# A change to a kernel

A Trainium2 kernel in raw Bass. Each change is traced through the code before it is run; then its result is given, and at the end why.

## The inputs

From the reference program:

~~~python
D_MODEL = 1024
BATCH = 1
SEQ = 256
DEPTH = 1
GRID_W = 64
CTX_LEN = 256
EPS = 1e-6
N_MOD = 6
SGU_WIDTH = 1024
SGU_CHUNK = 128
SGU_GROUPS = 8
SGU_GROUP_DIM = SGU_WIDTH // SGU_GROUPS
GLA_HEADS = 4
GLA_KEY_DIM = D_MODEL // 2
GLA_VAL_DIM = D_MODEL
GLA_HEAD_K = GLA_KEY_DIM // GLA_HEADS
GLA_HEAD_V = GLA_VAL_DIM // GLA_HEADS
GLA_RANK = 16
GLA_GATE_NORMALIZER = 16.0
GLA_CHUNK = 64
D_FF = 2816
CONV_K = 3
IN_SPLITS = (SGU_WIDTH, SGU_WIDTH, GLA_KEY_DIM, GLA_VAL_DIM, D_MODEL, D_MODEL, GLA_KEY_DIM, GLA_VAL_DIM, 2 * GLA_RANK)
D_IN = sum(IN_SPLITS)
OFF_KVG = sum(IN_SPLITS[:6])
DEPTH_2 = 2
N_MIXERS = 2
N_META = 16
GDN_HEADS = 8
GDN_HEAD_DIM = 128
GDN_WIDTH = GDN_HEADS * GDN_HEAD_DIM
GDN_CONV = 4
CHUNK = 64
META_PAD = (-N_META) % CHUNK
SC_WIDTH = D_MODEL
SC_CONV = 3
FFN_CONV = 3
N_LAYERS_A = (DEPTH_2 + 1) // 2
N_LAYERS_B = DEPTH_2 // 2
ALPHA = (2.0 * DEPTH_2) ** 0.25
BETA_INIT = (8.0 * DEPTH_2) ** -0.25
LN_EPS = 1e-5
RMS_EPS = 1e-6
L2_EPS = 1e-6
def setup_inputs(seed=0):
    out = dict(first_inputs(seed))
    for name, value in second_inputs(seed + 1).items():
        if name != "x":
            out[name + "_2"] = value
    return out
def setup_inputs(seed=0):
    import zlib
    import numpy as np
    out = dict(_drawn_inputs(seed))
    spreads = {}
    factors = {'c_ctx': 3.712,
     'b_ada': 4.296,
     'sgu_ln_g': 7.745,
     'sgu_ln_b': 64.0,
     'sgu_b': 3.903,
     'gla_b2': 8.0,
     'gla_norm_g': 4.202,
     'ffn_conv_b': 8.0,
     'a_norm_2': 22.965}
    for name, (base, spread) in spreads.items():
        noise = np.random.default_rng([zlib.crc32(name.encode()), seed]).standard_normal(out[name].shape)
        drawn = base * np.exp(spread * noise) if base else spread * noise
        out[name] = __import__('jax').numpy.asarray(drawn.astype(out[name].dtype))
    for name, factor in factors.items():
        out[name] = (out[name] * factor).astype(out[name].dtype)
    return out
~~~

## The kernel

This version passes the check below. Parts that the changes do not touch are left out, as marked.

~~~python
from contextlib import ExitStack
import numpy as np
import concourse.bass as bass
from concourse import mybir
F32 = mybir.dt.float32
F32R = mybir.dt.float32r
I32 = mybir.dt.int32
ALU = mybir.AluOpType
ACT = mybir.ActivationFunctionType
ds = bass.ds
P = 128
D = 1024
KD = D // P
N1 = 256
META = 16
N2 = META + N1
FF = 2816
KF = FF // P
# ... lines 19 to 24 left out
SLOTS = 4
UB = 8
CHUNKS = [(0, 16), (16, 128), (144, 128)]
# ... lines 28 to 43 left out
UNIT0, TILE0 = {}, {}
_u = _t = 0
for _name, _tiles, _units in LINEARS:
    UNIT0[_name], TILE0[_name] = _u, _t
# ... lines 48 to 56 left out
def bass_two_blocks(nc, a, out):
    ctx = ExitStack()
    with ctx:
        base = nc.sbuf_base + (-nc.sbuf_base) % 64
        where = [base]
        def at(name, shape, offset, dt=F32):
            return nc.alloc_sbuf_tensor_at(name, shape, dt, offset=offset)
# ... lines 64 to 71 left out
        w_hi = sb("w_hi", [P, SLOTS, UB, P], F32R)
        w_lo = sb("w_lo", [P, SLOTS, UB, P], F32R)
# ... lines 74 to 83 left out
        mod = sb("mod", [P, 2, 48])
# ... lines 85 to 88 left out
        gain = sb("gain", [P, 3, KD])
        eps6 = sb("eps6", [P, 2])
        part_sum = sb("part_sum", [P, N2])
# ... lines 92 to 100 left out
        rstd = sb("rstd", [P, 2 * N1])
# ... lines 102 to 104 left out
        sq = sb("sq", [P, KD, N2])
        arena = where[0]
# ... lines 107 to 158 left out
        ucv = at("ucv", [P, KD, N2], arena)
        row_move, row_sq, row_std, row_mean = (at(f"row_{n}", [P, N2], off + 8704 + 1088 * i)
                                               for i, n in enumerate(("move", "sq", "std", "mean")))
        cols = at("cols", [P, 4, 4], off + 8704 + 4352)
# ... lines 163 to 168 stand in the diff
        kr = at("kr", [P, HN, N2], arena)
        sz = at("sz", [P, HN, N2], arena)
        qr = at("qr", [P, HN, N2], arena + 8704)
        ksq = at("ksq", [P, HN, N2], area_s)
# ... lines 173 to 180 left out
        for c in (1, 2):
            o_ = arena + 17408 + 12288 * (c - 1)
            B = {n: at(f"{n}{c}", [P, HN, P], o_ + 4096 * i) for i, n in enumerate(("mt", "tt", "uu"))}
# ... lines 184 to 217 left out
        banks = [ctx.enter_context(nc.psum_tensor(f"bank{i}", [P, 512], F32)) for i in range(8)]
        def sems(names):
            return [sem(n) for n in names.split()]
        landed = [sem(f"landed{i}") for i in range(SLOTS)]
        hi_ready, lo_ready, unit_used, banks_free = sems("hi_ready lo_ready unit_used banks_free")
# ... lines 223 to 232 left out
        part_seq, sum_seq, sum_ready, warm, sq_seq, var_ready, mean_sq = sems("part_seq sum_seq sum_ready warm sq_seq var_ready mean_sq")
# ... lines 234 to 236 left out
        cols_ready, conv_scaled, val_scaled, rows_back, h_scaled = sems(
            "cols_ready conv_scaled val_scaled rows_back h_scaled")
        cx_scaled, v_ready, u_gated, tile_summed = sems("cx_scaled v_ready u_gated tile_summed")
        sq_ready, ms_ready, std_ready, mean_ready, cent_ready, normed = sems(
            "sq_ready ms_ready std_ready mean_ready cent_ready normed")
        split_hi, split_ready = sems("split_hi split_ready")
# ... lines 243 to 262 left out
        og01_ready, og01_hi, og2_ready = sems("og01_ready og01_hi og2_ready")
        stage_done = sem("stage_done")
        taken = {b: sem(f"bank{b}_taken") for b in (0, 1, 4, 5, 6, 7)}
        out_ready, stored = sems("out_ready stored")
# ... lines 267 to 273 stand in the diff
        half0 = (a_hi[:, :, 0:N1], a_lo[:, :, 0:N1])
        half1 = (a_hi[:, :, N1:], a_lo[:, :, N1:])
        def pair_bank(k):
            return banks[4 + k % 4][:, (k // 4) * N1:(k // 4 + 1) * N1]
        COLS0 = {"up1": 0, "b_cx": 2 * KF, "b_b": 2 * KF + 16, "up2": 2 * KF + 24}
# ... lines 279 to 282 left out
        def out_of(name):
            return TILE0[name] + TILES_OF[name] + 4
        GROUP0, GROUPS = UNIT0["w_v"] + SLOTS, 4
        reset = banks[6][:, :]
# ... lines 287 to 292 stand in the diff
            return (pair + 1) * TAPS[i] + (TAPS0[i] + TAPS[i] // 2 - 1)
        def banks_of(pair):
            return 2 * (pair % 4), 2 * (pair % 4) + 1
        def pairs(engine, first, last, step):
# ... lines 297 to 339 left out
        def _(sp):
            def small(dst, src, s):
                sp.dma_start(dst, src).then_inc(s, 16)
            def unit(src, s):
                sp.dma_start(w_raw[:, s], src).then_inc(landed[s], 16)
# ... lines 345 to 348 left out
            for j in range(4):
                if j >= 2:
                    sp.wait_ge(ada_done, j - 1)
                for half in range(2):
                    ks_ = slice(4 * half, 4 * half + 4)
                    sp.dma_start(adab[j % 2][:, ks_], a["w_ada_first"][j][:, ks_]).then_inc(ada_in[j % 2][half], 16)
# ... lines 355 to 366 left out
            def ada_rows(p):
                ring = ADA_RING[p]
                if ring in ADA_RING[:p]:
                    last = max(i for i in range(p) if ADA_RING[i] == ring)
                    sp.wait_ge(row_used, last + 1)
                sp.dma_start(adaw[ring][:], a["w_ada"][p].rearrange("p t d -> p (t d)").rearrange("p (t d) -> p t d", t=2)) \
                    .then_inc(row_in[ring], 16)
            u0 = 0
            for name, parts in STREAMS:
                if parts is None:
                    with sp.Fori(0, 2) as it:
                        for j in range(4):
                            for b, (k0, kn) in enumerate(DOWN_SPLIT):
                                n = 3 * j + b
                                sp.wait_ge(lo_ready, it * 12 + (u0 + n - 3))
                                unit_src = a[name][ds(it * 4 + j, 1), :, k0:k0 + kn] \
                                    .rearrange("o p k m -> (o p) k m")
# ... lines 384 to 389 stand in the diff
                        small(wba[:, :, 0:HN], a["w_ba"][:, :, HN:], gdn_in)
                        small(wba[:, :, 32:], a["w_ba"][:, :, 0:HN], gdn_in)
                        small(sel[:], a["sel"], gdn_in)
                        small(pick[:], a["pick"], gdn_in)
# ... lines 394 to 397 left out
                n = sum(TILES_OF[x_] for x_ in parts)
                first = 0
                if u0 == 0:
                    def slot_units(first_unit, last_unit):
                        for u in range(first_unit, last_unit):
                            sp.wait_ge(lo_ready, u - 3)
                            stream_unit(name, u, u % SLOTS)
                    def group_blocks(g):
                        u = GROUP0 + SLOTS * g
                        for j in range(4):
                            ks_ = slice(2 * j, 2 * j + 2)
                            sp.wait_ge(block_lo, 8 * (g - 1) + 2 * j + 2)
                            sp.dma_start(w_raw[:, :, ks_], a[name][u:u + SLOTS, :, ks_].rearrange("o p k m -> p o k m")) \
                                .then_inc(landed[j], 16)
                    sp.wait_ge(std_ready, 2)
                    sp.wait_ge(ada_done, 3)
# ... lines 414 to 423 left out
                    sp.wait_ge(ada_done, 4)
                    ada_rows(6)
                    sp.wait_ge(w2_clear, 1)
# ... lines 427 to 443 left out
                    sp.wait_ge(kd_ready, 2)
# ... lines 445 to 491 left out
        def _(pe):
# ... lines 493 to 501 left out
            def begin(cols, ops, split, tiles, beside=None):
                for k in range(KD):
                    pe.wait_ge(split_hi, 8 * split + k + 1)
                    for s in range(tiles):
                        tk = cols[s]
                        mm(banks[s][:, tk], w_hi[:, s, k], ops[0][:, k, tk], start=(k == 0), stop=False)
                        mm(banks[s][:, tk], w_lo[:, s, k], ops[0][:, k, tk], start=False, stop=False)
                    pe.wait_ge(split_ready, 8 * split + k + 1)
                    for s in range(tiles):
                        tk = cols[s]
                        ins = mm(banks[s][:, tk], w_hi[:, s, k], ops[1][:, k, tk], start=False, stop=(k == KD - 1))
                        if k == KD - 1:
                            ins.then_inc(unit_used, 1)
                    if beside is not None:
                        beside(k)
            def fill(n):
                for _ in range(n):
                    mm(banks[3][:, 0:P], ident[:], ident[:], start=True, stop=True)
            def lin(name, n, ops, split=None, its=None, tiles=None, beside=None, together=0, first=0):
                u0, t0 = UNIT0[name], TILE0[name]
                if together:
                    pe.wait_ge(lo_ready, u0 + together)
                    pe.wait_ge(banks_free, t0 + together)
                    begin([slice(first, n)] * together, ops, split, together, beside)
                    last = tiles[1] if tiles else SLOTS
                    if together < last:
                        lin(name, n, ops, tiles=(together, last), first=first)
                    if not tiles and its is None:
                        lin(name, n, ops, its=(1, TILES_OF[name] // 4), first=first)
                    return
                def tile(it, s):
                    pe.wait_ge(lo_ready, it * 4 + (u0 + s + 1))
                    pe.wait_ge(banks_free, it * 4 + (t0 + s + 1))
                    m = 0
                    for k in range(KD):
                        if s == 0 and split is not None:
                            pe.wait_ge(split_ready, 8 * split + k + 1)
                        for w_, x_ in ((w_hi, ops[0]), (w_hi, ops[1]), (w_lo, ops[0])):
                            ins = mm(banks[s][:, first:n], w_[:, s, k], x_[:, k, first:n], start=(m == 0), stop=(m == 3 * KD - 1))
                            m += 1
                    ins.then_inc(unit_used, 1)
                if tiles:
                    for t in range(*tiles):
                        tile(t // SLOTS, t % SLOTS)
                    return
                with pe.Fori(*(its or (0, TILES_OF[name] // 4))) as it:
                    for s in range(SLOTS):
                        tile(it, s)
            def up(i, n, ops, split, conv0=0, val0=0, norm=None):
                u0, t0 = UNIT0[f"up{i}"], TILE0[f"up{i}"]
                def tile(bank, s, split=None):
                    m = 0
                    tk = (slice(conv0, n), slice(val0, n))[s % 2]
                    for k in range(KD):
                        if split is not None:
                            pe.wait_ge(split_ready, 8 * split + k + 1)
                        for w_, x_ in ((w_hi, ops[0]), (w_hi, ops[1]), (w_lo, ops[0])):
                            ins = mm(banks[bank][:, tk], w_[:, s, k], x_[:, k, tk], start=(m == 0), stop=(m == 3 * KD - 1))
                            m += 1
                    ins.then_inc(unit_used, 1)
                def pair_of_tiles(pair, p, early=False):
                    conv, val = banks_of(p)
                    s = 2 * (p % 2)
                    pe.wait_ge(lo_ready, pair * 2 + (u0 + 1))
                    if not early:
                        pe.wait_ge(conv_seq, convolved(i, pair - 4))
                    tile(conv, s)
                    pe.wait_ge(lo_ready, pair * 2 + (u0 + 2))
                    if not early:
# ... lines 571 to 584 stand in the diff
                        if t < 6:
                            pe.wait_ge(banks_free, t0 + t - 3)
                        else:
                            pe.wait_ge(std_ready, norm + 1)
                        tile(t, t % SLOTS, split if t == 0 else None)
                        if t == 0:
                            statistics(norm)
                pairs(pe, 4, KF, pair_of_tiles)
            def down(i, n, its=(0, 2), first=0):
                name = f"down{i}"
                u0, t0 = UNIT0[name], TILE0[name]
                with pe.Fori(*its) as it:
                    for j in range(4):
                        pe.wait_ge(banks_free, it * 4 + (t0 + j + 1))
                        m = 0
                        for b, (k0, kn) in enumerate(DOWN_SPLIT):
                            s = (3 * j + b) % 4
                            pe.wait_ge(lo_ready, it * 12 + (u0 + 3 * j + b + 1))
                            for k in range(kn):
                                if j == 0:
                                    pe.wait_ge(g_ready, KF * i + k0 + k + 1)
                                for w_, x_ in ((w_hi, g_hi), (w_hi, g_lo), (w_lo, g_hi)):
                                    ins = mm(banks[j][:, first:n], w_[:, s, k], x_[:, k0 + k, first:n],
                                             start=(m == 0), stop=(m == 3 * KF - 1))
                                    m += 1
                            ins.then_inc(unit_used, 1)
            def claim_tile(i, name, t):
                if t < 4:
                    pe.wait_ge(banks_free, TILE0[name] + t + 1)
                elif t == 7:
                    pe.wait_ge(moved, i - LN0 + 1)
            def down_tiles(j, first, tiles):
                i, name = LN0 + 1, f"down{j}"
                u0 = UNIT0[name]
                for t in tiles:
                    claim_tile(i, name, t)
                    m = 0
                    for b, (k0, kn) in enumerate(DOWN_SPLIT):
                        s = (3 * t + b) % 4
                        pe.wait_ge(lo_ready, u0 + 3 * t + b + 1)
# ... lines 625 to 631 left out
                        ins.then_inc(unit_used, 1)
            def mixer_tiles(i, name, ops, first, tiles, split=None):
                u0 = UNIT0[name]
                for t in tiles:
                    s = t % SLOTS
                    pe.wait_ge(lo_ready, u0 + t + 1)
# ... lines 638 to 656 left out
            def b_cx_tiles():
                u0, t0 = UNIT0["b_cx"], TILE0["b_cx"]
# ... lines 659 to 671 left out
            def b_b_tiles():
                u0, t0 = UNIT0["b_b"], TILE0["b_b"]
# ... lines 674 to 685 left out
            def rms(i):
                pe.wait_ge(part_seq, 9 * (i - RMS_F) + 9)
                mm(banks[5][:, 0:N1], over_d, part_sum[:, 0:N1], start=True, stop=False)
                for t in (3, 7):
                    pe.wait_ge(sq_ready, 8 * i + t + 1)
                    ins = mm(banks[5][:, 0:N1], over_d, sq[:, t, 0:N1], start=False, stop=(t == 7))
                ins.then_inc(ms_ready, 1)
# ... lines 693 to 886 left out
            def output_squares():
                for b in range(2):
                    pe.wait_ge(banks_free, TILE0["oms"] + b + 1)
# ... lines 890 to 906 left out
            lin("w_u", N1, half0, tiles=(0, 1))
            keys(1, (2, 3))
            lin("w_u", N1, half0, tiles=(1, 4))
            states(1)
            lin("w_u", N1, half0, tiles=(4, 8))
            lin("w_r", N1, half0, tiles=(0, 4))
            spatial()
            lin("w_r", N1, half0, tiles=(4, 8))
            outputs()
            lin("w_ga", N1, half0)
            output_squares()
            lin("w_gb", N1, half0)
# ... lines 919 to 927 stand in the diff
                for b in BANKS[name]:
                    if TURN[name, b]:
                        pe.wait_ge(taken[b], TURN[name, b])
            def claimed(name, cols, rows):
                for (heads, dst), b in zip(heads_in(name, cols, rows), BANKS[name]):
# ... lines 933 to 938 left out
            def a_in(first, last):
                lin("a_in", N2, whole2, tiles=(first, last), first=Z0 if first >= 24 else 0)
# ... lines 941 to 945 left out
            def broadcast_g(c):
                c0, cn = CHUNKS[c]
                for heads, dst in claimed(f"g{c}", cn, cn):
                    for i in range(dst.shape[1]):
                        ins = mm(dst[:, i], sel[:, heads.start + i, 0:cn], tok[:, 1, c0:c0 + cn], start=True, stop=True)
                ins.then_inc(stage_done, 1)
            def products(name, c, src):
                c0, cn = CHUNKS[c]
# ... lines 954 to 959 left out
            def by_token(name, c, src):
                c0, cn = CHUNKS[c]
# ... lines 962 to 1243 left out
        def _(act):
# ... lines 1245 to 1249 left out
            def fn(out_, in_, f, **kw):
                return nc.scalar.activation(out_, in_, f, **kw)
            def round_unit(u, s):
                act.wait_ge(landed[s], u * 4 + 16 - 4 * s)
                fn(w_hi[:, s], w_raw[:, s], ACT.Copy).then_inc(hi_ready, 1)
            def lin(name, evac, its=None, after=None):
                u0 = UNIT0[name]
                with act.Fori(*(its or (0, TILES_OF[name] // 4))) as it:
                    for s in range(SLOTS):
                        act.wait_ge(unit_used, it * 4 + (u0 + s + 1))
                        if evac is not None:
                            evac(it * 4 + s, s)
                        round_unit(it * 4 + (u0 + s + 4), s)
                        if after is not None:
                            after(it * 4 + s)
# ... lines 1265 to 1282 left out
            def split(i, dst, src, ready, count, shift=None, first=0):
                for k in range(KD):
                    act.wait_ge(ready, count + k + 1)
                    if shift is None:
                        ins = fn(dst[:, k], src[:, k], ACT.Copy)
                    else:
                        ins = fn(dst[:, k, first:], src[:, k, first:], ACT.Identity, bias=shift(k))
                    ins.then_inc(split_hi, 1)
            def column(name, i):
                return pv[:, PV[name] + i:PV[name] + i + 1]
            def square_after(name):
                def after(t):
                    act.wait_ge(banks_free, t + (TILE0[name] + 5))
                    fn(sq[:, ds(t, 1), 0:N1], x[:, ds(t, 1)], ACT.Square).then_inc(sq_ready, 1)
                return after
            def root(i, n, e):
                act.wait_ge(ms_ready, i + 1)
                c0, c1, bank = {RMS_CTX: (N1, 0, 4), RMS_X: (0, N1, 4)}.get(i, (0, 0, 5))
# ... lines 1301 to 1313 left out
            def modulated(j):
                act.wait_ge(xr_ready, 2 * j + 2)
                for k in (2 * j, 2 * j + 1):
                    act.wait_ge(gain_ready, j + 1)
                    for jj, src in enumerate((xr, ctxt)):
                        ins = fn(a_hi[:, k, jj * N1:(jj + 1) * N1], src[:, k], ACT.Identity, scale=gain[:, jj, k:k + 1],
                                 bias=mod[:, jj, k:k + 1])
# ... lines 1321 to 1444 left out
            for n in range(2):
                fn(mv[:, n, 2:3], mv[:, n, 1:2], ACT.Sqrt, bias=eps6[:, 0:1]).then_inc(vs_std, 1)
# ... lines 1447 to 1456 left out
            for b in range(4):
                act.wait_ge(o_done, b + 1)
                fn(osq[:].rearrange("p h v t -> p (h v) t")[:, b::4], banks[4 + b][:, :].rearrange("p (k t) -> p k t", k=2),
                   ACT.Square).then_inc(osq_ready, 1)
            split(S_GU, half1[0], gu, gated, 0)
            lin("w_ga", lambda t, s: fn(ga[:, ds(t, 1)], banks[s][:, 0:N1].unsqueeze(1), ACT.Sigmoid).then_inc(banks_free, 1))
            for b in range(2):
                act.wait_ge(oms_done, b + 1)
                fn(orstd[:, 2 * b:2 * b + 2], banks[b][:, :].rearrange("p (h t) -> p h t", h=2), ACT.Sqrt,
                   bias=eps6[:, 0:1]).then_inc(ostd_ready, 1)
# ... lines 1467 to 1469 left out
            lin("w_gb", lambda t, s: fn(gb[:, ds(t, 1)], banks[s][:, 0:N1].unsqueeze(1), ACT.Sigmoid).then_inc(banks_free, 1))
            for k in range(KD):
                act.wait_ge(ob_ready, k % 4 + 1)
                if k >= 4:
                    act.wait_ge(split_ready, 8 * S_O + k - 3)
                fn(half0[0][:, k], pair_bank(k), ACT.Copy, scale=column("gla_norm_g", k)).then_inc(split_hi, 1)
            lin("w_br_a", None)
            def round_merged(t):
                act.wait_ge(merged, t + 1)
                fn(half1[0][:, t], pair_bank(t), ACT.Copy).then_inc(split_hi, 1)
            u0 = UNIT0["w_br_b"]
            for t in range(KD):
                act.wait_ge(unit_used, u0 + t + 1)
                if t:
                    round_merged(t - 1)
                if t == KD - 1:
# ... lines 1486 to 1506 stand in the diff
                def value(pair, p):
                    act.wait_ge(unit_used, pair * 2 + (u0 + 2))
                    round_unit(pair * 2 + (u0 + 5), 2 * (p % 2) + 1)
                def activate(pair, p):
                    act.wait_ge(conv_seq, convolved(i, pair) if p < KF - 1 else TAPS0[i] + TAPS[i] * KF)
                    fn(gbuf[:, p % 2, first:n], cbuf[:, p % 4, first:n], f).then_inc(act_done, 1)
                def step(pair, p):
# ... lines 1514 to 1521 stand in the diff
                pairs(act, 2, KF, step)
                round_g(KF - 2, KF - 2)
                activate(KF - 1, KF - 1)
                round_g(KF - 1, KF - 1)
            ffn(0, N1, ACT.Gelu, PV["conv1_w"] + 4 * KF, PV["conv1_b"])
            nc.scalar.preload_act_table(ACT.Sqrt)
            down(0, square_after("down0"))
# ... lines 1529 to 1532 left out
            split(S_H, whole2[0], h, normed, 8)
            u0, t0 = UNIT0["a_in"], TILE0["a_in"]
            def region(p):
                return ((kr, qr, vr)[p // HN])[:, p % HN]
            def tap3(p):
                act.wait_ge(unit_used, u0 + p + 1)
# ... lines 1539 to 1541 left out
                fn(region(p), banks[p % SLOTS][:, 0:N2], ACT.Copy, scale=pv[:, w:w + 1]).then_inc(conv_evac, 1)
            def gate(p):
                act.wait_ge(unit_used, u0 + p + 1)
                if p == 24:
                    act.wait_ge(stage_done, DONE["kt0"])
                    act.wait_ge(banks_free, t0 + 23 + 5)
                fn(sz[:, p - 24, Z0:], banks[p % SLOTS][:, Z0:N2], ACT.Silu).then_inc(banks_free, 1)
            def rounded(p):
                act.wait_ge(unit_used, u0 + p + 1)
                round_unit(u0 + p + 4, p % SLOTS)
            def activated(p):
                act.wait_ge(banks_free, t0 + p + 5)
                fn(region(p), region(p), ACT.Silu).then_inc(conv4_act, 1)
            def squared(p):
# ... lines 1556 to 1558 left out
                fn(ksq[:, p % HN], region(p), ACT.Square).then_inc(ksq_ready, 1)
# ... lines 1560 to 1767 left out
            def round_early(name, heads, ready, view=None):
# ... lines 1769 to 1772 left out
                fn(a3_hi[:, heads, Z0:N01], b[:, o_:o_ + n * (N01 - Z0)].rearrange("p (h t) -> p h t", h=n), ACT.Copy,
                   scale=a_norm).then_inc(og01_hi, 1)
# ... lines 1775 to 1798 left out
            def before_norm(i, name, units, split, late, shifts=None):
                j, u0, tk = i - LN0, UNIT0[name], slice(LN_FROM[i - LN0], N2)
                saved = [0]
                def rounds(t, first, last):
                    for u in range(u0 + units * t + first, u0 + units * t + last):
                        act.wait_ge(unit_used, u + 1)
                        round_unit(u + 4, u % SLOTS)
                def hi(t):
                    act.wait_ge(tile_ready, 8 * j + t + 1)
                    fn(a2_hi[:, t, tk], banks[t][:, tk], ACT.Copy, scale=gains_and_shifts(i)[:, t, 0:1]).then_inc(split_hi, 1)
                def squares(last):
                    for t in range(saved[0], min(saved[0] + 2, last)):
                        act.wait_ge(split_ready, 8 * split + t + 1)
# ... lines 1812 to 1814 left out
                        fn(banks[t][:, tk], banks[t][:, tk], ACT.Square).then_inc(sq_ready, 1)
# ... lines 1816 to 1825 left out
                fn(row_move[:, tk], banks[7][:, tk], ACT.Copy, scale=-4.0).then_inc(move_ready, 1)
# ... lines 1827 to 1837 left out
            def mean_rows(i):
                tk = slice(LN_FROM[i - LN0], N2)
                act.wait_ge(ms_ready, i + 1)
                fn(rstd[:, tk], banks[6][:, tk], ACT.Square).then_inc(mean_sq, 1)
                fn(row_mean[:, tk], banks[6][:, tk], ACT.Copy, scale=-1.0).then_inc(mean_out, 1)
# ... lines 1843 to 1849 left out
            def rows_to_banks(i, n):
                tk = slice(LN_FROM[n - LN0 + 1], N2)
                act.wait_ge(g_ready, KF * i + 20)
                fn(banks[6][:, tk], row_mean[:, tk], ACT.Copy, scale=-1.0)
                fn(banks[7][:, tk], row_std[:, tk], ACT.Copy).then_inc(rows_back, 1)
            def shift(i, t):
                frm = LN_FROM[i - LN0 + 1]
# ... lines 1857 to 1863 stand in the diff
                    fn(conv_d[:, p % 4:p % 4 + 1], b[:, N2 + 1:N2W], ACT.Copy, scale=taps_sum[:, i - 1, ds(pair, 1)])
                    fn(cols[:, p % 4, 0:1], b[:, N2:N2 + 1], ACT.Copy).then_inc(cols_ready, 1)
                    round_unit(pair * 2 + (u0 + 4), 2 * (p % 2))
                def centre(pair, p):
                    if p >= 4:
                        act.wait_ge(act_done, pair + (j0 - 3))
                    act.wait_ge(conv_scaled, pair * 2 + (q0 + 2))
                    fn(cbuf[:, p % 4, val0:N2], banks[banks_of(p)[0]][:, val0:N2], ACT.Identity,
                       scale=pv[:, ds(pair + w_center, 1)]).then_inc(centre_done, 1)
                def round_g(pair, p):
                    act.wait_ge(glu_done, pair + (j0 + 1))
                    fn(g_hi[:, ds(pair, 1), val0:N2], banks[banks_of(p)[1]][:, val0:N2].unsqueeze(1), ACT.Copy) \
                        .then_inc(g_rounded, 1)
                def value(pair, p):
                    act.wait_ge(unit_used, pair * 2 + (u0 + 2))
                    fn(cols[:, p % 4, 2:4], banks[banks_of(p)[1]][:, N2:N2W], ACT.Copy).then_inc(cols_ready, 1)
                    round_unit(pair * 2 + (u0 + 5), 2 * (p % 2) + 1)
                def activate(pair, p):
                    act.wait_ge(conv_seq, convolved(i, pair) if p < KF - 1 else TAPS0[i] + TAPS[i] * KF)
                    fn(gbuf[:, p % 2, val0:N2], cbuf[:, p % 4, val0:N2], ACT.Silu, bias=conv_d[:, p % 4:p % 4 + 1]) \
                        .then_inc(act_done, 1)
                def step(pair, p):
                    columns(pair, p)
                    if p == 0:
                        mean_rows(norm)
                        value(pair, p)
# ... lines 1890 to 1904 left out
            def square_shifted(i):
                for k in range(4):
                    act.wait_ge(cent_ready, k + 1)
                    first = LN_FROM[i - LN0]
                    fn(sq[:, k, first:], h[:, k, first:], ACT.Square).then_inc(sq_ready, 1)
            def square_h(name, first):
                def after(t):
                    act.wait_ge(banks_free, t + (TILE0[name] + 5))
                    fn(sq[:, ds(t, 1), first:], h[:, ds(t, 1), first:], ACT.Square).then_inc(sq_ready, 1)
# ... lines 1914 to 1973 left out
        def _(dve):
# ... lines 1975 to 1996 left out
            def normalise(i, y, n, ops, of, shift, gain, src, by, first=0):
                for k in range(KD + 1):
                    if k < KD:
                        v.scalar_tensor_tensor(y[:, k, first:], src[:, k, first:], gain(k), by, ALU.mult, ALU.mult) \
                            .then_inc(normed, 1)
                    if k:
                        remainder(i, k - 1, ops, of[:, k - 1:k, first:], shift and shift(k - 1), first)
# ... lines 2004 to 2189 left out
            for b in range(4):
                dve.wait_ge(sgu_done, b + 1)
                bias = rows[:, 2].rearrange("p (k t) -> p k t", k=8)[:, b::4].unsqueeze(2).broadcast_to([P, 2, 2, P])
# ... lines 2193 to 2212 left out
            def begin_sum():
                v.memset(part_sum[:], 0.0).then_inc(part_seq, 1)
            def add_to_sum(q, t, s, src):
                if s < 3:
                    dve.wait_ge(part_seq, t + (9 * q + 1))
                    part = part_sum[:, 0:src.shape[-1]].unsqueeze(1)
                    v.tensor_tensor(part, part, src, ALU.add).then_inc(part_seq, 2 if s == 2 else 1)
            def lin(name, take):
                u0 = UNIT0[name]
                with dve.Fori(0, TILES_OF[name] // 4) as it:
                    for s in range(SLOTS):
                        dve.wait_ge(unit_used, it * 4 + (u0 + s + 1))
                        take(it * 4 + s, s)
            def down(name, take):
                u0 = UNIT0[name]
                with dve.Fori(0, 2) as it:
                    for j in range(4):
                        dve.wait_ge(unit_used, it * 12 + (u0 + 3 * j + 3))
                        take(it * 4 + j, j)
            for k in range(KD):
                dve.wait_ge(split_hi, 8 * S_O + k + 1)
                v.scalar_tensor_tensor(half0[1][:, k], pair_bank(k), col("gla_norm_g", k), half0[0][:, k].bitcast(F32),
                                       ALU.mult, ALU.subtract).then_inc(split_ready, 1)
            dve.wait_ge(split_ready, 8 * S_O + 8)
            u0 = UNIT0["w_br_a"]
            for t in range(KD):
                dve.wait_ge(unit_used, u0 + t + 1)
                v.tensor_tensor(pair_bank(t), banks[t % SLOTS][:, 0:N1], ga[:, t], ALU.mult).then_inc(banks_free, 1)
            u0, t0 = UNIT0["w_br_b"], TILE0["w_br_b"]
            for t in range(KD + 1):
                if t < KD:
                    dve.wait_ge(unit_used, u0 + t + 1)
                    v.tensor_tensor(gb[:, t], banks[t % SLOTS][:, 0:N1], gb[:, t], ALU.mult).then_inc(banks_free, 1)
                if t:
                    dve.wait_ge(split_hi, 8 * S_MERGED + t)
                    v.tensor_tensor(half1[1][:, t - 1], pair_bank(t - 1), half1[0][:, t - 1].bitcast(F32), ALU.subtract) \
                        .then_inc(split_ready, 1)
                if t < KD:
                    dve.wait_ge(banks_free, t0 + t + 5)
                    v.tensor_tensor(pair_bank(t), gb[:, t], pair_bank(t), ALU.add).then_inc(merged, 1)
            def residual(i, name, j):
                def take(t, s):
                    v.scalar_tensor_tensor(x[:, ds(t, 1)], banks[s][:, 0:N1].unsqueeze(1), mod[:, 0, ds(t + j * KD, 1)],
                                           x[:, ds(t, 1)], ALU.mult, ALU.add).then_inc(banks_free, 1)
                    if s < 3:
                        dve.wait_ge(sq_ready, t + (8 * i + 1))
# ... lines 2259 to 2268 stand in the diff
                link(v.tensor_tensor(taps_sum[:, i], pv[:, w0:w0 + KF], pv[:, w0 + KF:w0 + 2 * KF], ALU.add))
                v.tensor_tensor(taps_sum[:, i], taps_sum[:, i], pv[:, w0 + 2 * KF:w0 + 3 * KF], ALU.add)
            def ffn(i, n, taps, first=0):
                j0, half = KF * i, len(taps) // 2
                def tap(m, pair, p):
                    w, to, frm = taps[m]
                    dst = to(cbuf[:, p % 4, 0:n])
                    v.scalar_tensor_tensor(dst, frm(banks[banks_of(p)[0]][:, 0:n]), pv[:, ds(pair + w, 1)], dst,
                                           ALU.mult, ALU.add).then_inc(conv_seq, 1)
                def glu(pair, p):
                    dve.wait_ge(act_done, pair + (j0 + 1))
                    val = banks[banks_of(p)[1]][:, first:n]
                    v.tensor_tensor(val, gbuf[:, p % 2, first:n], val, ALU.mult).then_inc(glu_done, 1)
                def rest(pair, p):
                    dve.wait_ge(g_rounded, pair + (j0 + 1))
                    jj = ds(pair, 1)
                    v.tensor_tensor(g_lo[:, jj, first:n], banks[banks_of(p)[1]][:, first:n].unsqueeze(1),
                                    g_hi[:, jj, first:n].bitcast(F32), ALU.subtract).then_inc(g_ready, 1)
                def step(pair, p):
                    seq = first_half(i, pair - 1)
                    for m in range(half):
# ... lines 2290 to 2292 left out
                        if p < KF:
                            if m == 0:
                                dve.wait_ge(centre_done, pair + (j0 + 1))
# ... lines 2296 to 2317 left out
                dve.wait_ge(g_ready, j0 + KF)
# ... lines 2319 to 2328 left out
            hx = h[:, :, META:]
# ... lines 2330 to 2335 left out
            t0 = TILE0["a_in"]
# ... lines 2337 to 2572 left out
            def outputs(name, i, c, squares):
                c0, cn = CHUNKS[c]
# ... lines 2575 to 2606 left out
            def scaled(src, heads, tk):
# ... lines 2608 to 2649 left out
            def add_to_h(i, name, units):
                j, u0, t0 = i - LN0, UNIT0[name], TILE0[name]
# ... lines 2652 to 2721 left out
            def after(n):
                dve.wait_ge(dve_seq, n)
            def before_norm(i, name, units, split, late):
                j, u0, t0, first = i - LN0, UNIT0[name], TILE0[name], LN_FROM[i - LN0]
# ... lines 2726 to 2797 left out
            def statistics(i):
# ... lines 2799 to 2801 left out
                link(v.scalar_tensor_tensor(var, var, 1e-5, rstd[:, tk], ALU.add, ALU.subtract))
# ... lines 2803 to 2809 left out
            def h_less_mean(i, k):
                nk = slice(LN_FROM[i - LN0 + 1], N2)
                return mark(v.tensor_tensor(h[:, k, nk], h[:, k, nk], banks[6][:, nk], ALU.subtract))
            def h_times_std(i, k, n):
                nk = slice(LN_FROM[i - LN0 + 1], N2)
                after(n)
                v.scalar_tensor_tensor(h[:, k, nk], banks[7][:, nk], gains_and_shifts(i)[:, k, 0:1], h[:, k, nk],
                                       ALU.mult, ALU.mult).then_inc(h_scaled, 1)
            def normed_h(i, n):
                dve.wait_ge(rows_back, n)
                marks = [h_less_mean(i, k) for k in range(KD)]
# ... lines 2821 to 2827 stand in the diff
                    return banks[banks_of(p)[1]][:, val0:N2]
                def conv_mean(pair, p):
                    dve.wait_ge(cols_ready, pair * 2 + (c0 + 1))
                    less_mean(conv_of(p), cols[:, p % 4, 0:1]).then_inc(conv_scaled, 1)
                def conv_std(pair, p):
                    dve.wait_ge(conv_scaled, pair * 2 + (q0 + 1))
                    times_std(conv_of(p)).then_inc(conv_scaled, 1)
                def val_mean(pair, p):
                    dve.wait_ge(cols_ready, pair * 2 + (c0 + 2))
                    less_mean(val_of(p), cols[:, p % 4, 2:3]).then_inc(val_scaled, 1)
                def val_std(pair, p):
                    dve.wait_ge(val_scaled, pair * 2 + (q0 + 1))
                    times_std(val_of(p)).then_inc(val_scaled, 1)
                def tap(m, pair, p):
                    w, to, frm = taps[m]
                    dst = to(cbuf[:, p % 4, 0:N2])
                    v.scalar_tensor_tensor(dst, frm(banks[banks_of(p)[0]][:, 0:N2]), pv[:, ds(pair + w, 1)], dst,
                                           ALU.mult, ALU.add).then_inc(conv_seq, 1)
                def first_tap(pair, p):
                    dve.wait_ge(centre_done, pair + (j0 + 1))
# ... lines 2848 to 2851 left out
                def glu(pair, p):
                    dve.wait_ge(val_scaled, pair * 2 + (q0 + 2))
                    dve.wait_ge(act_done, pair + (j0 + 1))
                    v.scalar_tensor_tensor(val_of(p), val_of(p), cols[:, p % 4, 3:4], gbuf[:, p % 2, val0:N2],
                                           ALU.add, ALU.mult).then_inc(glu_done, 1)
                def rest(pair, p):
                    dve.wait_ge(g_rounded, pair + (j0 + 1))
                    jj = ds(pair, 1)
                    v.tensor_tensor(g_lo[:, jj, val0:N2], val_of(p).unsqueeze(1), g_hi[:, jj, val0:N2].bitcast(F32),
                                    ALU.subtract).then_inc(g_ready, 1)
# ... lines 2862 to 2896 left out
            c0, u_done = COLS0["b_cx"], {}
# ... lines 2898 to 2935 left out
            c0 = COLS0["b_b"]
# ... lines 2937 to 2977 left out
    pair = [t for j in range(KF) for t in (j, KF + j)]
# ... lines 2979 to 3038 left out
~~~

## The check

Each version is built for the chip and then run in the instruction-level simulator with its race detector on. The run must end, and the outputs must be finite and agree with the reference within bounds. A version can fail by a data race, a semaphore race, a deadlock, NaN or inf, wrong values, a read of memory that it has not written, or a refusal by the build. The simulator fills memory that was never written with NaN and refuses most reads of bytes that still belong to an earlier tile. The race detector takes semaphore waits and drains, with what follows from them, as order. Queue order serves between TensorE's matmuls and transposes, except in the row-tile case below; on another engine it does not order a compute instruction's write after an earlier compute instruction's read, whatever the distance. It also counts as data races, when nothing orders them, two engines on one PSUM bank and 32-partition quadrant, reads included; two matmuls from different row tiles of one tiling mode into one bank and quadrant; and two Pool instructions in which different Q7 cores both read or both write the same 16 partitions, the cores being counted from each operand's start partition. A wait on an engine's compute instruction covers its earlier compute instructions. Most reads of SBUF or PSUM bytes last written under another tensor's name are refused, padding included.

## Change 1, to the kernel above

~~~diff
--- before.py
+++ after.py
@@ -163,6 +163,8 @@
         conv_d = at("conv_d", [P, 4], off + 8704 + 4352 + 64)
         u_hi = at("u_hi", [P, KD, N2], arena + 8704, F32R)
         u_lo = at("u_lo", [P, KD, N2], arena + 17408, F32R)
+        n_hi = at("n_hi", [P, KD, N1 + 2], arena + 61440, F32R)
+        n_lo = at("n_lo", [P, KD, N1 + 2], arena + 69696, F32R)
         N2W = N2 + 2
         a2_hi = at("a2_hi", [P, KD, N2W], area_a, F32R)
         a2_lo = at("a2_lo", [P, KD, N2W], area_a + 8768, F32R)
@@ -267,7 +269,7 @@
         RMS_CTX, RMS_X, RMS_F, RMS_END, LN0 = 0, 1, 2, 3, 4
         LN_SUMS = 18
         LN_FROM = (Z0, B1, B2, B3)
-        S_X, S_GU, S_O, S_MERGED, S_F, S_H, S_ON, S_LN0, S_LN1, S_U, S_LN2 = range(11)
+        S_X, S_GU, S_O, S_MERGED, S_N, S_F, S_H, S_ON, S_LN0, S_LN1, S_U, S_LN2 = range(12)
         whole = (a_hi, a_lo)
         whole2 = (a2_hi[:, :, 0:N2], a2_lo[:, :, 0:N2])
         wide2 = (a2_hi, a2_lo)
@@ -287,6 +289,10 @@
         whole_chunks = [banks[7][:, 0:8 * HG].rearrange("p (h c) -> p h c", h=HG), dec[:, 1]]
         TAPS = [8, 2, 2]
         TAPS0 = [0, 8 * KF, 10 * KF]
+        def scaled_before(i):
+            return 2 * KF * (i - 1) + 2
+        def normed_in(k):
+            return banks[6 + k % 4 // 2][:, (k % 2) * N1:(k % 2 + 1) * N1]
         def first_half(i, pair):
             return (2 * pair + 1) * (TAPS[i] // 2) + TAPS0[i]
         def convolved(i, pair):
@@ -384,6 +390,7 @@
                                 sp.dma_start(w_raw[:, n % 4, 0:kn], unit_src).then_inc(landed[n % 4], 16)
                     if name == "down0":
                         sp.wait_ge(split_ready, 8 * S_F + 8)
+                        sp.wait_ge(unit_used, UNIT0["up0"] + 2)
                         small(h[:, :, 0:META], a["meta"], h_in)
                         small(levels[:], a["levels"], gdn_in)
                         sp.wait_ge(wba_clear, 1)
@@ -571,14 +578,35 @@
                         pe.wait_ge(g_ready, pair + (KF * i - 3))
                     tile(val, s + 1)
                 if norm is None:
-                    pe.wait_ge(lo_ready, u0 + 3)
-                    pe.wait_ge(banks_free, t0 + 3)
-                    begin([slice(conv0, n), slice(val0, n), slice(conv0, n)], ops, split, 3)
-                    pe.wait_ge(lo_ready, u0 + 4)
-                    pe.wait_ge(banks_free, t0 + 4)
-                    tile(3, 3)
-                    for p in range(2, 4):
-                        pair_of_tiles(p, p, True)
+                    for t in range(2):
+                        pe.wait_ge(lo_ready, u0 + t + 1)
+                        pe.wait_ge(banks_free, t0 + t + 1)
+                        for k in range(KD):
+                            if t == 0 and k == KD - 1:
+                                rms(RMS_F)
+                            if t == 0:
+                                pe.wait_ge(split_ready, 8 * S_N + k + 1)
+                            for m, (w_, x_) in enumerate(((w_hi, n_hi), (w_hi, n_lo), (w_lo, n_hi))):
+                                ins = mm(banks[t][:, 0:N1 + 2], w_[:, t, k], x_[:, k], start=(k == 0 and m == 0),
+                                         stop=(k == KD - 1 and m == 2))
+                        ins.then_inc(unit_used, 1)
+                    for k in range(KD):
+                        pe.wait_ge(split_hi, 8 * split + k + 1)
+                        for t in range(2, 5):
+                            if k == 0:
+                                pe.wait_ge(lo_ready, u0 + t + 1)
+                                if t < 4:
+                                    pe.wait_ge(banks_free, t0 + t + 1)
+                            mm(banks[t][:, 0:n], w_hi[:, t % SLOTS, k], ops[0][:, k], start=(k == 0), stop=False)
+                            mm(banks[t][:, 0:n], w_lo[:, t % SLOTS, k], ops[0][:, k], start=False, stop=False)
+                        pe.wait_ge(split_ready, 8 * split + k + 1)
+                        for t in range(2, 5):
+                            ins = mm(banks[t][:, 0:n], w_hi[:, t % SLOTS, k], ops[1][:, k], start=False, stop=(k == KD - 1))
+                            if k == KD - 1:
+                                ins.then_inc(unit_used, 1)
+                    pe.wait_ge(lo_ready, u0 + 6)
+                    tile(5, 1)
+                    pair_of_tiles(3, 3, True)
                 else:
                     for t in range(8):
                         pe.wait_ge(lo_ready, u0 + t + 1)
@@ -919,9 +947,7 @@
             lin("w_br_a", N1, half1, S_GU)
             lin("w_br_b", N1, half0, S_O)
             lin("w_o", N1, half1, S_MERGED)
-            rms(RMS_F)
-            fill(12)
-            up(0, N1, half0, S_F)
+            up(0, N1, half1, S_F)
             down(0, N1)
             rms(RMS_END)
             def claim(name):
@@ -1486,21 +1512,37 @@
                     round_merged(t)
                 round_unit(u0 + t + 4, t % SLOTS)
             nc.scalar.preload_act_table(ACT.Sqrt)
-            lin("w_o", None, after=square_after("w_o"))
+            fn(n_hi[:, :, N1:], mod[:, 0, 24:32].unsqueeze(2).broadcast_to([P, KD, 2]), ACT.Copy)
+            def square_and_scale(t):
+                act.wait_ge(banks_free, t + (TILE0["w_o"] + 5))
+                fn(sq[:, ds(t, 1), 0:N1], x[:, ds(t, 1)], ACT.Square).then_inc(sq_ready, 1)
+                fn(n_hi[:, ds(t, 1), 0:N1], x[:, ds(t, 1)], ACT.Copy, scale=gain[:, 2, ds(t, 1)]).then_inc(split_hi, 1)
+            lin("w_o", None, after=square_and_scale)
             root(RMS_F, N1, 0)
-            split(S_F, half0[0], h[:, :, 0:N1], normed, 0, lambda k: mod[:, 0, 24 + k:25 + k])
+            act.wait_ge(unit_used, UNIT0["up0"] + 1)
+            round_unit(UNIT0["up0"] + 4, 0)
+            for k in range(KD):
+                act.wait_ge(normed, k + 1)
+                fn(half1[0][:, k], normed_in(k), ACT.Identity, bias=mod[:, 0, 24 + k:25 + k]).then_inc(split_hi, 1)
+                if k == 2:
+                    act.wait_ge(unit_used, UNIT0["up0"] + 2)
+                    round_unit(UNIT0["up0"] + 5, 1)
             def ffn(i, n, f, w_center, bias, first=0):
                 u0, j0 = UNIT0[f"up{i}"], KF * i
                 nc.scalar.preload_act_table(f)
                 def centre(pair, p):
-                    act.wait_ge(unit_used, pair * 2 + (u0 + 1))
+                    if p:
+                        act.wait_ge(unit_used, pair * 2 + (u0 + 1))
+                    else:
+                        act.wait_ge(conv_scaled, 2)
                     if p >= 4:
                         act.wait_ge(act_done, pair + (j0 - 3))
                     kw = {"scale": pv[:, ds(pair + w_center, 1)]}
                     if bias is not None:
                         kw["bias"] = pv[:, ds(pair + bias, 1)]
                     fn(cbuf[:, p % 4, first:n], banks[banks_of(p)[0]][:, first:n], ACT.Identity, **kw).then_inc(centre_done, 1)
-                    round_unit(pair * 2 + (u0 + 4), 2 * (p % 2))
+                    if p:
+                        round_unit(pair * 2 + (u0 + 4), 2 * (p % 2))
                 def round_g(pair, p):
                     act.wait_ge(glu_done, pair + (j0 + 1))
                     fn(g_hi[:, ds(pair, 1), first:n], banks[banks_of(p)[1]][:, first:n].unsqueeze(1), ACT.Copy).then_inc(g_rounded, 1)
@@ -1514,8 +1556,8 @@
                     centre(pair, p)
                     if p >= 2:
                         round_g(pair - 2, p - 2)
-                    value(pair, p)
                     if p >= 1:
+                        value(pair, p)
                         activate(pair - 1, p - 1)
                 for p in range(2):
                     step(p, p)
@@ -1857,7 +1899,7 @@
                 act.wait_ge(h_scaled, 8 * (i - LN0) + t + 1)
                 fn(h[:, t, frm:], h[:, t, frm:], ACT.Identity, bias=gains_and_shifts(i)[:, t, 1:2]).then_inc(shifted, 1)
             def ffn_normed(i, norm, conv0, val0, w_center):
-                u0, j0, q0 = UNIT0[f"up{i}"], KF * i, 2 * KF * (i - 1)
+                u0, j0, q0 = UNIT0[f"up{i}"], KF * i, scaled_before(i)
                 def columns(pair, p):
                     act.wait_ge(unit_used, pair * 2 + (u0 + 1))
                     b = banks[banks_of(p)[0]]
@@ -2259,10 +2301,49 @@
                         add_to_sum(i - RMS_F, t, s, sq[:, ds(t, 1), 0:N1])
                 begin_sum()
                 return take
-            hx = h[:, :, 0:N1]
-            lin("w_o", residual(RMS_F, "w_o", 2))
+            def scaled_rest(t):
+                dve.wait_ge(split_hi, 8 * S_N + t + 1)
+                v.scalar_tensor_tensor(n_lo[:, t, 0:N1], x[:, t], gain[:, 2, t:t + 1], n_hi[:, t, 0:N1].bitcast(F32),
+                                       ALU.mult, ALU.subtract).then_inc(split_ready, 1)
+            u0 = UNIT0["w_o"]
+            grown = banks[4][:, 0:N1]
+            dve.wait_ge(split_ready, 8 * S_MERGED + KD)
+            v.memset(grown, 0.0).then_inc(part_seq, 1)
+            for t in range(KD):
+                dve.wait_ge(unit_used, u0 + t + 1)
+                v.scalar_tensor_tensor(x[:, t], banks[t % SLOTS][:, 0:N1], mod[:, 0, t + 16:t + 17], x[:, t],
+                                       ALU.mult, ALU.add).then_inc(banks_free, 1)
+                if t == 1:
+                    dve.wait_ge(split_hi, 8 * S_N + 1)
+                    v.tensor_tensor(n_lo[:, :, N1:], mod[:, 0, 24:32].unsqueeze(2).broadcast_to([P, KD, 2]),
+                                    n_hi[:, :, N1:].bitcast(F32), ALU.subtract)
+                if t:
+                    scaled_rest(t - 1)
+                if t % 4 < 3:
+                    dve.wait_ge(sq_ready, 8 * RMS_F + t + 1)
+                    dve.wait_ge(part_seq, t + 1)
+                    v.tensor_tensor(part_sum[:, 0:N1] if t == KD - 2 else grown, grown, sq[:, t, 0:N1], ALU.add) \
+                        .then_inc(part_seq, 2 if t % 4 == 2 else 1)
+            scaled_rest(KD - 1)
             inverse(RMS_F, N1)
-            normalise(S_F, hx, N1, half0, hx, lambda k: mod[:, 0, 24 + k:25 + k], lambda k: gain[:, 2, k:k + 1], x, rstd[:, 0:N1])
+            for k in range(KD + 1):
+                if k < KD:
+                    if k > 1:
+                        dve.wait_ge(split_ready, 8 * S_F + k - 1)
+                    v.scalar_tensor_tensor(normed_in(k), x[:, k], gain[:, 2, k:k + 1], rstd[:, 0:N1], ALU.mult, ALU.mult) \
+                        .then_inc(normed, 1)
+                if k:
+                    dve.wait_ge(split_hi, 8 * S_F + k)
+                    v.scalar_tensor_tensor(half1[1][:, k - 1], normed_in(k - 1), mod[:, 0, 23 + k:24 + k],
+                                           half1[0][:, k - 1].bitcast(F32), ALU.add, ALU.subtract).then_inc(split_ready, 1)
+            for t, scaled in enumerate((conv_scaled, val_scaled)):
+                dve.wait_ge(unit_used, UNIT0["up0"] + t + 1)
+                tile = banks[t][:, 0:N1]
+                v.tensor_tensor(tile, tile, rstd[:, 0:N1], ALU.mult).then_inc(scaled, 1)
+                v.tensor_copy(cols[:, t, 0:1], banks[t][:, N1:N1 + 1])
+                dve.wait_ge(scaled, 1)
+                v.tensor_scalar(tile, tile, cols[:, t, 0:1], None, ALU.add).then_inc(scaled, 1)
+            dve.wait_ge(val_scaled, 2)
             v.memset(wba[:], 0.0).then_inc(wba_clear, 1)
             for i in range(2):
                 w0 = PV["conv2_w"] + 3 * KF * i
@@ -2821,7 +2902,7 @@
                 for k in range(KD):
                     h_times_std(i, k, marks[k])
             def ffn_normed(i, norm, taps, conv0, val0):
-                j0, q0, c0 = KF * i, 2 * KF * (i - 1), COLS0[f"up{i}"]
+                j0, q0, c0 = KF * i, scaled_before(i), COLS0[f"up{i}"]
                 def conv_of(p):
                     return banks[banks_of(p)[0]][:, conv0:N2]
                 def val_of(p):
~~~

### Trace

1. The diff, hunk by hunk.
- SBUF: n_hi at arena+61440 and n_lo at arena+69696, each [P, 8, 258] F32R.
- Splits: S_N is inserted (value 4), S_F becomes 5, and the range grows to 12.
- Helpers: scaled_before(i) = 2*KF*(i-1)+2. normed_in(k) is a 256-column half of bank 6 or 7.
- SP: the h META load also waits for unit_used up0+2.
- PE up(0): tiles 0 and 1 come from n_hi/n_lo (258 columns), with rms inside tile 0. Tiles 2-4 run together, then 5, then pair 3. The separate rms and fill(12) go, and the operand becomes half1.
- ACT: the shift columns of n_hi, square_and_scale, early round_unit calls, half1 from normed_in, and changes to centre/value for p = 0.
- ACT ffn_normed: q0 is rebased.
- DVE: w_o is unrolled with the sum in bank 4, then scaled_rest, normalisation through banks 6/7, and repair of banks 0 and 1 with rstd and cols.
- DVE ffn_normed: q0 is rebased.

2. Sizes. 8*258*4 = 8256 bytes and 61440+8256 = 69696, so n_hi and n_lo abut without overlapping. The arena's other tenants at those offsets are in left-out lines. Under the new names, ACT writes n_hi[:, :, N1:] before the first split_hi of S_N, and n_hi[:, t, 0:N1] with it. DVE writes the n_lo columns at t = 1 before scaled_rest(0), whose split_ready PE awaits. Every byte tile 0 reads is written first.

3. Do the counts agree? split_hi gains 8 from square_and_scale (S_N), then 8 from the half1 loop (S_F). split_ready gains 8 from scaled_rest, then 8 from the remainder. These match 8*S_N+k+1 and 8*S_F+k+1. part_seq goes: memset 1, t=0 →2, t=1 →3, t=2 →5, t=4 →6, t=5 →7, t=6 →9. The waits t+1 are 1, 2, 3, 5, 6, 7, all exact. rms wants 9, as before.

4. Could rms within tile 0 deadlock? PE reaches k = 7 with split_ready 8*S_N+7, then waits for part_seq 9 and sq_ready 8. DVE supplies part_seq at t = 6 and ACT supplies sq_ready; neither needs tile 0. inverse follows scaled_rest(7), which needs only split_hi. No cycle appears. The rms group uses bank 5 while tile 0's group is in bank 0, so neither start clears the other's bits.

5. Reuse of half1. It was w_o's operand. ACT's lin waits for all eight unit_used values of w_o before the new writes, and DVE does too. That rewrite is ordered.

6. PE on banks 4 to 7. Tile 4 starts after split_hi 8*S_F+1. That follows normed 1, which DVE issues after its last use of grown. Tile 5 and pair 3 start after split_ready 8*S_F+8, which covers DVE's last normed_in read, and split_hi 8*S_F+8 covers ACT's. Pair 3 with early=True is safe on banks 6 and 7.

7. Banks 6 and 7 between ACT and DVE. `6 + k % 4 // 2` evaluates left to right as 6 + ((k % 4) // 2):
- k=0: bank 6, columns 0:256
- k=1: bank 6, columns 256:512
- k=2, 3: bank 7
- k=4, 5: bank 6 again
DVE at k=0 writes bank 6 and raises normed to 1. ACT passes `act.wait_ge(normed, k + 1)` and reads bank 6, columns 0:256. DVE moves to k=1; `if k > 1` is false, so nothing is awaited, and it writes bank 6, columns 256:512. Does anything order that write against ACT's read? DVE's wait for split_hi 8*S_F+1 stands after the k=1 write, and ACT's read needs only normed 1. Neither precedes the other. Both accesses cover all four quadrants of bank 6. The Trainium skill's page "PSUM — Partial Sum Buffer" says two engines on one bank and quadrant collide even at disjoint columns.

8. The same loop continued. After split_hi 8*S_F+1, DVE reads normed_in(0) in bank 6 for the remainder, while ACT, with normed at 2, may read normed_in(1) in bank 6. Two readers of one bank are also a conflict. At k=3, DVE waits for split_ready 8*S_F+2, which says ACT finished k=1, and writes bank 7 while ACT may be reading normed_in(2) there. The older pair_bank uses `banks[4 + k % 4]`, which puts neighbours in different banks; normed_in does not.

9. The repair of banks 0 and 1. DVE issues tensor_tensor with then_inc(scaled, 1), then `v.tensor_copy(cols[:, t, 0:1], ...)` without an increment, then `dve.wait_ge(scaled, 1)`, then tensor_scalar with cols[:, t, 0:1] as its pointer scalar. Does the wait cover the copy? It names the earlier tensor_tensor, so no. The skill's page "VectorE: DVE Perf Modes" says queue order and the DRAIN do not make a same-engine read-after-write safe, and that a [P,1] scalar is read stale. This is a second unordered pair, for t=0 and t=1.

10. Remaining places. centre(0) awaits conv_scaled 2, and the two early round_unit calls use units up0+4 and up0+5, which the `if p` guards then skip, so each is rounded once. The repair leaves conv_scaled and val_scaled at 2, which scaled_before's +2 matches. Whether mod[:, 0, 24:32] is ordered before ACT's earlier read lies in left-out lines.

11. Weighing. Counts, sizes and the PE order hold. The first fault met is the bank 6 conflict between DVE's write of normed_in(1) and ACT's read of normed_in(0), unordered by any wait. The unguarded cols copy follows. Both would be reported as data races by an order-based detector, ahead of any value comparison.

Verdict before the run: it fails with a data race (chance of passing: 4 in 100).

### Result

The version failed with a data race.

~~~text
PsumBankConflict: PSUM bank conflict (core 0): Activation READ(bank6) and the earlier DVE WRITE(bank6) both use PSUM bank 6, partitions 0-31, and nothing orders them: the earlier instruction is DVE instruction #309 and engine Activation is only synchronized with DVE instructions through #308.
Prior Instruction I-12824 : DVE TensorScalarPtr out=[dt.float32@bank6_set+256:[[512, 128], [1, 256]]] in=[dt.float32@x_73_set+256:[[2048, 128], [1, 256]], dt.float32@gain_65_set+17:[[24, 128], [1, 1]], dt.float32@rstd_74_set:[[512, 128], [1, 256]]] op0=AluOpType.mult reverse0=False op1=AluOpType.mult reverse1=False apply_transpose=False is_tensor_scalar_addr=False is_scalar_tensor_tensor=True is_tensor_tensor_scan=False negate_second_output=False  update:S[normed]++1
Current Instruction I-10239 : ACT Activation wait:S[normed]>=1 out=[dt.float32r@a_hi_52_set+256:[[4096, 128], [1, 256]]] in=[dt.float32@bank6_set:[[512, 128], [1, 256]], dt.float32@mod_60_set+24:[[96, 128], [1, 1]], 1, 0] func=ActivationFunctionType.Identity  update:S[split_hi]++1
~~~

## Trying a fix

Step 7 found it: DVE #309 writes normed_in(1) at bank6+256 while Activation, synchronized only through #308 by normed>=1, reads normed_in(0). Neighbouring k need different banks. Step 9's cols copy is mended too, by issuing it before the incremented tensor_tensor.

~~~diff
--- before.py
+++ after.py
@@ -293,5 +293,5 @@
             return 2 * KF * (i - 1) + 2
         def normed_in(k):
-            return banks[6 + k % 4 // 2][:, (k % 2) * N1:(k % 2 + 1) * N1]
+            return banks[6 + k % 2][:, (k // 2 % 2) * N1:(k // 2 % 2 + 1) * N1]
         def first_half(i, pair):
             return (2 * pair + 1) * (TAPS[i] // 2) + TAPS0[i]
@@ -2340,6 +2340,6 @@
                 dve.wait_ge(unit_used, UNIT0["up0"] + t + 1)
                 tile = banks[t][:, 0:N1]
+                v.tensor_copy(cols[:, t, 0:1], banks[t][:, N1:N1 + 1])
                 v.tensor_tensor(tile, tile, rstd[:, 0:N1], ALU.mult).then_inc(scaled, 1)
-                v.tensor_copy(cols[:, t, 0:1], banks[t][:, N1:N1 + 1])
                 dve.wait_ge(scaled, 1)
                 v.tensor_scalar(tile, tile, cols[:, t, 0:1], None, ALU.add).then_inc(scaled, 1)
~~~

While ACT reads normed_in(k), DVE can reach only the remainder of k-1 and the write of k+1, both in the other bank; its remainder of k waits for ACT. The four cells stay distinct and split_ready still guards their reuse. The wait on scaled now covers the cols copy. No count changes. The chief risk is a hidden fault in left-out lines, such as other tenants of the n_hi, n_lo or cols bytes. Chance of passing: 74 in 100.

The patched version passed the check.

The pass confirms the two edits together, in the simulator; the patched version was not run on a chip. The bank choice cures the conflict without adding a wait and keeps the overlap of the two engines and the four cells. The reordered `cols` copy was not tested alone, and no run reported its fault, so the code alone argues for that edit. The printed lines show no other place to mend.

## Why change 1 failed

The deciding rule, in the message and in the Trainium skill's page "PSUM — Partial Sum Buffer", is that two engines on one bank and quadrant conflict even at disjoint columns. Before the change, these lines normalised into `h[:, :, 0:N1]` in SBUF, where no PSUM bank is shared.

A chip could be harmed too: where two such accesses overlap in time, the page reports error 1004 and mostly wrong data for the reader, while a write that collides only with a read landed intact. Whether the two accesses overlap in this kernel was not tried on a chip.

The trace in hindsight. The verdict was right, and step 7 decided it. Step 4 misstates one number: `sq_ready` 8 is the eighth square of this group, and the value that `rms(RMS_F)` waits for is 8*RMS_F+8 = 24. Step 8's later conflicts follow from the code but were not run; the new bank choice removes them too. Step 9's fault follows from the code as well, but step 11's forecast that both would be reported was not borne out: the message names the bank conflict alone. The pass of the patched version, which keeps the counts, arena offsets and waits of steps 2 to 6, settles those for the check. Step 10's ordering of `mod` rested on left-out lines.

To carry over. When a change moves a two-engine ping-pong from SBUF into PSUM, compute the bank of each index and check that indices which the two engines may touch at the same time, with no wait between them, fall in different banks or different 32-partition quadrants, since disjoint columns of one bank and quadrant still conflict. Check also that a same-engine wait names the producer of the scalar or a later compute instruction of that engine.
